# A change to a kernel

A Trainium2 kernel in raw Bass. Each change is traced through the code before it is run; then its result is given, and at the end why.

## The inputs

From the reference program:

~~~python
D_MODEL = 1024
BATCH = 1
SEQ = 256
DEPTH = 2
HEAD_DIM = 64
MIX_WIDTH = D_MODEL
MOBA_HEADS = 6
MLSTM_HEADS = 4
SWA_Q_HEADS = 6
SWA_KV_HEADS = 2
MOBA_WIDTH = MOBA_HEADS * HEAD_DIM
MLSTM_WIDTH = MLSTM_HEADS * HEAD_DIM
SWA_Q_WIDTH = SWA_Q_HEADS * HEAD_DIM
SWA_KV_WIDTH = SWA_KV_HEADS * HEAD_DIM
MOBA_BLOCK = 256
MOBA_TOPK = 3
MOBA_Q_CHUNK = 64
MLSTM_CHUNK = 64
CONV_WIDTH = 4
SWA_WINDOW = 128
ROPE_THETA = 10000.0
D_FF = 4 * D_MODEL
NORM_EPS = 1e-6
IN_SPLITS = (MOBA_WIDTH, MOBA_WIDTH, MOBA_WIDTH, SWA_Q_WIDTH, SWA_KV_WIDTH, SWA_KV_WIDTH, 2 * MLSTM_WIDTH, MLSTM_WIDTH, MLSTM_WIDTH, MLSTM_HEADS, MLSTM_HEADS)
IN_WIDTH = sum(IN_SPLITS)
GRID_W = 64
CTX_LEN = 256
N_Q_HEADS = 8
N_KV_HEADS = 2
GQA_GROUP = N_Q_HEADS // N_KV_HEADS
ATTN_WIDTH = N_Q_HEADS * HEAD_DIM
KV_WIDTH = N_KV_HEADS * HEAD_DIM
CONV_GROUPS = 4
CONV_WIDTH_2 = CONV_GROUPS * 64
CONV_K = 3
FOURIER_GROUPS = 4
FOURIER_GROUP_DIM = 64
N_BRANCHES = 3
D_FF_2 = 4 * D_MODEL
Q_BLOCK = 128
def setup_inputs(seed=0):
    out = dict(first_inputs(seed))
    for name, value in second_inputs(seed + 1).items():
        if name != "x":
            out[name + "_2"] = value
    return out
def setup_inputs(seed=0):
    import zlib
    import numpy as np
    out = dict(_drawn_inputs(seed))
    spreads = {}
    factors = {'conv_b': 4.109,
     'igate_b': 41.654,
     'mlstm_norm': 4.577,
     'moba_q_norm': 8.0,
     'moba_k_norm': 8.0,
     'swa_q_norm': 8.0,
     'swa_k_norm': 8.0,
     'swa_sinks': 3.645,
     'ctx_2': 8.0,
     'c_ctx_2': 3.045,
     'b_mod_2': 4.688,
     'g_norm1_2': 4.441,
     'g_norm2_2': 3.526,
     'g_q_2': 8.0,
     'g_k_2': 8.0}
    for name, (base, spread) in spreads.items():
        noise = np.random.default_rng([zlib.crc32(name.encode()), seed]).standard_normal(out[name].shape)
        drawn = base * np.exp(spread * noise) if base else spread * noise
        out[name] = __import__('jax').numpy.asarray(drawn.astype(out[name].dtype))
    for name, factor in factors.items():
        out[name] = (out[name] * factor).astype(out[name].dtype)
    return out
~~~

## The kernel

This version passes the check below. Parts that the changes do not touch are left out, as marked.

~~~python
from contextlib import ExitStack
from itertools import islice
import numpy as np
import concourse.bass as bass
from concourse import mybir
F32 = mybir.dt.float32
F32R = mybir.dt.float32r
ALU = mybir.AluOpType
ACT = mybir.ActivationFunctionType
AX_X = mybir.AxisListType.X
P = 128
D = 1024
KT = D // P
S = 256
NT = S // P
DEPTH = 2
# ... lines 17 to 46 left out
MOD_K = 11
MERGE_BANK = (0, 1, 3, 4)
GATE_EVACS = (3, 3, 4, 6, 7, 8)
# ... lines 50 to 55 stand in the diff
    around = 0
    def __init__(self, c, groups, step=1, around=False):
        self.around = Slot.around if around else None
        Slot.around += around
        self.c, self.here, self.step, self.n = c, groups > 0, step, 2 * groups
        self.g, self.groups = Slot.made, groups
        self.set = Slot.sets
        Slot.made += groups
        Slot.sets += self.here
        self.next = c + self.n
    def at(self, j):
        return self.c + self.step * j + (self.around is not None and j >= 2)
    def first_weights(self):
        return self.c + 2 if self.around is not None else self.next
    def uses(self):
        return 3 if self.around is not None else 1
class Layer:
    def __init__(self, l):
        c = LAYERS[-1].end if l else 0
        self.m_in = Slot(c, 2 * (l > 0), around=l > 0)
        self.c_in = self.m_in.next
        self.m_o = Slot(self.c_in + 11, 4)
        self.c_o = self.m_o.next
        self.c_mlp = self.c_o + 4
        self.end = self.c_mlp + 32
LAYERS = []
for _l in range(DEPTH):
    LAYERS.append(Layer(_l))
class Pass:
    def __init__(self, p):
        self.p, self.layer, self.stream = p, (0, 0, 1)[p], (1, 0, 0)[p]
        mini = p == 2
        self.mini = mini
        self.c = (PASSES[-1].end if p else LAYERS[-1].end) + mini
# ... lines 90 to 96 stand in the diff
        self.end = self.c_mlp + 32 + self.m_mlp.n
        self.g = GR1 * DEPTH + GR2 * p + mini
        self.u = UC1 * DEPTH + UC2 * p
        self.t = 10 * DEPTH + 4 * p + 4 * mini
        self.src = SRC1 * DEPTH + p + mini
        self.norm = 2 * DEPTH + p + mini
        self.pow = 5 * DEPTH + 4 * p + 2 * mini
        self.mlp = DEPTH + p
        self.qk = p + mini
        self.att = 16 * p
    def ck(self, k):
        return self.c_in + k + min(max(k - MOD_K, 0), self.m_o.n)
# ... lines 109 to 116 left out
TAIL_BANK = 4
C_AT = 6
# ... lines 119 to 125 stand in the diff
NTH = {c: i for i, c in enumerate(SPLITS)}
class Early:
    def __init__(self, q, mini):
        self.q, self.stream = q, 1 if mini else q.stream
        self.src, self.t, self.norm, self.pow = ((q.src - 1, q.t - 4, q.norm - 1, q.pow - 2) if mini else
                                                 (q.src, q.t, q.norm, q.pow))
EARLY = {DEPTH - 1: Early(PASSES[0], False), PASSES[0].mlp: Early(PASSES[1], False), PASSES[1].mlp: Early(PASSES[2], True)}
WITH_GATES = [k.m_in.first_weights() for k in LAYERS]
STEPS1 = 10
NORM_STEPS = [STEPS1 * l for l in range(DEPTH)]
K_ID, K_ONE, K_TRI = 0, 128, 256
K_M = 384
K_R1 = K_M + 512
# ... lines 139 to 151 stand in the diff
    t[:, K_M + 128:K_M + 256] = causal
    t[:, K_M + 256:K_M + 384] = window
# ... lines 154 to 160 left out
    for at, a in ((K_R1, ang), (K_R2, ang2)):
        for f, fn in enumerate((np.cos, np.sin)):
            v = fn(a.astype(np.float32)).astype(np.float32).reshape(NT, P, 32)
            for n in range(NT):
                t[:, at + f * 64 + n * 32:at + f * 64 + n * 32 + 32] = v[n]
    k = np.arange(S)
    w = 2 * np.pi * ((k[:, None] * k[None, :]) % S) / S
    for f, fn in enumerate((np.cos, np.sin)):
# ... lines 169 to 173 left out
    for f, v in enumerate((np.cos(w) / 8.0, -np.sin(w) / 8.0)):
        for b in range(2):
            t[b * 64:b * 64 + 64, K_BD + f * 128 + b * 64:K_BD + f * 128 + b * 64 + 64] = v
    return t
def build(nc, a, out):
    with ExitStack() as ctx:
        at = [16512]
        def sb(name, shape, dt=F32, where=None):
            size = 4 * int(np.prod(shape[1:]))
            offset = at[0] if where is None else where
            if where is None:
                at[0] += (size + 31) // 32 * 32
            return nc.alloc_sbuf_tensor_at(name, shape, dt, offset=offset)
        def sem(name):
            return ctx.enter_context(nc.semaphore(name))
# ... lines 189 to 192 left out
        X = sb("X", [P, NT, D])
# ... lines 194 to 198 left out
        at_z = at[0]
        Z = sb("Z", [P, NT, ZW])
        QKT = sb("QKT", [P, NSL // 2, S])
        GN = sb("GN", [P, DEPTH, 4, DH])
        at[0] = at_z + 32768
        at_pm = at[0]
        PM = sb("PM", [P, 2, 512])
        at_pt = at[0]
        PTS = sb("PTS", [P, 2, 512])
        CT = sb("CT", [P, K_W])
        PAR = sb("PAR", [P, 256])
        MOD = sb("MOD", [P, DEPTH, 48, 2])
        MN = sb("MN", [P, DEPTH, ML_H * DH])
        IFB = sb("IFB", [P, DEPTH, 2 * ML_H])
        SK = sb("SK", [P, DEPTH, SWA_H])
        NSK = sb("NSK", [P, DEPTH, SWA_H])
        GQ2 = sb("GQ2", [P, DEPTH, 2, DH])
        C32 = sb("C32", [P, KT, C_AT + 32])
# ... lines 217 to 233 left out
        RR = sb("RR", [P, NT, 4])
        DEN = sb("DEN", [P, NT, 4])
# ... lines 236 to 244 stand in the diff
        XP = sb("XP", [P, 4, S + 3])
        CV = sb("CV", [P, 4, S])
        ME = sb("ME", [P, 3, ML_H, P])
        at_ptm = at[0]
        PTM = sb("PTM", [P, 3, ML_H, P])
        V65 = sb("V65", [P, NT, ML_H, DH + 1], F32, at_yn + 4 * (MOBA_H + ML_H) * DH)
        PR0 = sb("PR0", [P, P], F32, at_z)
        PR1 = sb("PR1", [P, P], F32, at_z + 512)
# ... lines 253 to 257 left out
        DG = sb("DG", [P, NT, ML_H, P], F32, at_ptm)
        SG = sb("SG", [P, 4, S], F32, at_ptm)
# ... lines 260 to 265 stand in the diff
        A12 = sb("A12", [P, 2, 2, S], F32, at_yn)
        YT = sb("YT", [P, QH // 2, S], F32, at_yn + 4096)
# ... lines 268 to 270 left out
        DGB = sb("DGB", [P, 8, P], F32, at_z)
        at_end = at[0]
        at[0] = at_scratch
        CTX = sb("CTX", [P, NT, D])
        QK2 = sb("QK2", [P, NT, 12, DH])
        at_qt2 = at[0]
# ... lines 277 to 284 left out
        at[0] = max(at_end, at[0])
        assert at[0] <= nc.sbuf_usable_end, at[0]
        IDM = CT[:, K_ID:K_ID + P]
        ONES = CT[:, K_ONE:K_ONE + P]
        TRI = CT[:, K_TRI:K_TRI + P]
        PS = ctx.enter_context(nc.psum_tensor("PS", [P, 8, 512], F32))
# ... lines 291 to 297 left out
        s_lo = sem("chunk_split_done")
        s_used = sem("chunk_used")
# ... lines 300 to 305 stand in the diff
        s_sel = sem("selector_loaded")
        s_init = sem("pool_constants")
# ... lines 308 to 357 left out
        s_gl = sem("gate_log")
# ... lines 359 to 379 left out
        s_hl = sem("hidden_low")
# ... lines 381 to 417 left out
        s_tv = sem("tile_scaled_by_vector")
        s_dgb = sem("gate_diagonals")
# ... lines 420 to 426 stand in the diff
        gates = nc.dram_tensor("gate_lines", (NG * len(PASSES), D), F32, kind="Internal").ap()
        def tiled(w, l, r, kt, c, n):
            return w[l, r:r + kt * P, c:c + n].rearrange("(a p) n -> p a n", p=P)
        def mlp_chunks(up, down, l):
            for i in range(4):
                for j in (2 * i, 2 * i + 1):
                    for h in range(2):
                        yield tiled(up, l, 0, KT, 512 * j + 256 * h, 256), KT, 256
                for j in (2 * i, 2 * i + 1):
                    for h in range(2):
                        yield tiled(down, l, 512 * j, 4, 512 * h, 512), 4, 512
        def halves(w, l, c):
            for h in range(2):
                yield tiled(w, l, 512 * h, 4, c, 512), 4, 512
# ... lines 441 to 447 stand in the diff
            yield from islice(mods, 2)
            yield tiled(w, l, 0, KT, C_LV + ML_H * DH, LOG), KT, LOG
            yield from mods
            for c in (C_LQK, C_LQK + 256):
                yield tiled(w, l, 0, KT, c, 256), KT, 256
            yield from halves(w, l, 0)
            yield tiled(w, l, 0, KT, 512, 256), KT, 256
            for c in (768, 1280):
                yield from halves(w, l, c)
            yield tiled(w, l, 0, KT, C_LV, 256), KT, 256
            yield from mod_chunks(LAYERS[l].m_o)
            for c in (0, 512):
                yield from halves(a["w_out"], l, c)
            yield from mlp_chunks(a["w_up"], a["w_down"], l)
        def chunk_words(c):
            return KT * LOG if c in WITH_GATES else CW
        def chunks2(q):
            w, l = a["w_in_2"], q.layer
            if q.mini:
                yield tiled(w, l, 0, KT, B_K, 256), KT, 256
            mods = mod_chunks(q.m_in)
            yield from islice(mods, 2 if q.m_in.around is not None else 4)
            yield tiled(w, l, 0, KT, 0, 256), KT, 256
            yield from mods
            for c in (256, 512, B_F):
                yield tiled(w, l, 0, KT, c, 256), KT, 256
            yield from halves(w, l, B_Q)
            yield tiled(w, l, 0, KT, B_K, 256), KT, 256
            mods = mod_chunks(q.m_o)
            for k in range(7, 19):
                yield tiled(w, l, 512 * ((k - 7) % 2), 4, B_G + 512 * ((k - 7) // 2), 512), 4, 512
                if k >= MOD_K:
                    yield from islice(mods, 1)
# ... lines 481 to 513 left out
        def probs(h):
            return PM[:, h % 2, 0:384] if h // 2 % 2 == 0 else PMB[:, h % 2, 0:384]
# ... lines 516 to 520 left out
        def _(sp):
            for t in range(NT):
                sp.dma_start(X[:, t, :], a["x"][0, P * t:P * t + P, :]).then_inc(s_xin[t], 16)
            def const(dst, src):
                sp.dma_start(dst, src).then_inc(s_cst, 16)
            def small_parameters():
# ... lines 527 to 532 left out
                sp.dma_start(IFB[:, :, 0:4], a["igate_b"].partition_broadcast(P)).then_inc(s_ifb, 16)
                sp.dma_start(IFB[:, :, 4:8], a["fgate_b"].partition_broadcast(P)).then_inc(s_ifb, 16)
            def load(c, src, kt, n):
                if c >= RAW_N:
                    sp.wait_ge(s_used, c - RAW_N + 1 + HL_N)
                dst = RAW[:, c % RAW_N, 0:kt * n].rearrange("p (a n) -> p a n", a=kt)
                sp.dma_start(dst, src).then_inc(s_raw[c % RAW_N], 16)
            n_row = [0]
            def rows(dst, src):
                sp.dma_start(dst, src.partition_broadcast(P)).then_inc(s_row, 16)
                n_row[0] += 1
            def parameter_rows():
                sp.dma_start(CT[:, K_M:K_W], a["constants"][:, K_M:K_W]).then_inc(s_row, 16)
                for i, name in enumerate(("moba_q_norm", "moba_k_norm", "swa_q_norm", "swa_k_norm")):
                    rows(GN[:, :, i, :], a[name])
                rows(MN[:, :, :], a["mlstm_norm"].rearrange("l h d -> l (h d)"))
# ... lines 549 to 557 stand in the diff
                    if c == ROWS_AFTER:
                        parameter_rows()
                        assert n_row[0] + 1 == N_ROWS
                    if c == LAYERS[-1].c_mlp:
                        sp.wait_ge(s_src, SRC1 * l + 3)
# ... lines 563 to 569 stand in the diff
                sp.dma_start(GTB[:, :], gates[n].partition_broadcast(P)).then_inc(s_gtb, 16)
            for q in PASSES:
                for k, (src, kt, n) in enumerate(chunks2(q)):
                    c = q.c - q.mini + k
                    if c == q.ck(18):
                        gate_to_dram(NG * q.p, 0)
# ... lines 576 to 581 stand in the diff
        def _(pool):
            nc.gpsimd.memset(NHALF[:, :], -0.5)
            nc.gpsimd.memset(XP[:, :, 0:3], 0.0).then_inc(s_init, 1)
            pool.wait_ge(s_init, 1)
            def rsqrt(n, width, at=0):
                pool.wait_ge(s_ms, n + 1)
                nc.gpsimd.tensor_tensor(RS[:, at:at + width], MS[:, at:at + width], NHALF[:, 0:width],
                                        ALU.pow).then_inc(s_rs, 1)
            for l in range(DEPTH):
# ... lines 591 to 595 left out
                for j, width in enumerate((8, 2 * (NQK - 12), 8, 2)):
                    rsqrt(5 * l + 1 + j, width)
            pool.wait_ge(s_src, SRC1 * DEPTH - 1)
            nc.gpsimd.memset(CXP[:, :, 0:1], 0.0)
            nc.gpsimd.memset(CXP[:, :, S + 1:S + 2], 0.0).then_inc(s_pad, 1)
            for q in PASSES:
                if q.mini:
                    rsqrt(q.pow - 2, 2)
                    rsqrt(q.pow - 1, 2)
                for j, width in enumerate((2 * KVH if q.mini else 2, 2 * (QH + KVH))):
# ... lines 606 to 609 left out
        def _(act):
# ... lines 611 to 613 left out
            def link(ins):
                chain[0] += 1
                ins.then_inc(s_av, 1)
                act.wait_ge(s_av, chain[0])
            def const(dst, src):
                act.dma_start(dst, src).then_inc(s_cst, 16)
            act.dma_start(CT[:, 0:K_M], a["constants"][:, 0:K_M]).then_inc(s_ct, 16)
            for name, row, n in (("ln1", 0, 16), ("ln2", 16, 16), ("g_norm1_2", 32, 16), ("g_norm2_2", 48, 16)):
                const(PR0[row:row + n, :], a[name].rearrange("l (k p) -> (l k) p", p=P))
            def parameters():
                act.wait_ge(s_par, 1)
                cast(PAR[:, 0:120], PS[:, 2, 0:120])
                cast(PAR[:, 128:236], PS[:, 2, 128:236]).then_inc(s_parc, 1)
                act.wait_ge(s_parc, 1)
            def silu_c():
                nc.scalar.activation(SGC[:, :], PAR[:, 64:80], ACT.Sigmoid).then_inc(s_cs, 1)
# ... lines 630 to 651 left out
            def high(n, scale=None, shift=None, steps=range(4)):
                for s in steps:
# ... lines 654 to 664 left out
                    for j in range(2):
                        last = nc.scalar.activation(out[:, j, :],
                                                    PS[:, norm_bank(n, s), 256 * j:256 * j + 256], ACT.Identity,
                                                    scale=scale(2 * s + j),
# ... lines 669 to 682 left out
            def rows_out(m, bank, chunks=True):
                if m.here:
                    if m.around is None:
                        act.wait_ge(s_used, m.at(m.n - 1) + 1 + HL_N)
                    else:
                        act.wait_ge(s_mset, m.around + 1)
                    cast(ROWS[:, :], PS[:, bank, :]).then_inc(s_mrow, 1)
# ... lines 690 to 692 left out
            def mlp(q, c, u, late=NO_SLOT):
                e = EARLY.get(q)
                for i in range(4):
                    for j in range(8):
                        if j < 4 and wide(i, j):
                            b = wide_banks(j)
                            act.wait_ge(s_used, c + 8 * i + j + late.n + 1 + HL_N)
                            act.wait_ge(s_hl, 16 * q + 4 * i + j - 1)
# ... lines 701 to 707 left out
                        if e and i == 3 and j == 5:
                            act.wait_ge(s_hl, 16 * q + 16)
                            act.wait_ge(s_scl, 2 * e.q.layer + 1)
# ... lines 711 to 726 left out
            for l in range(DEPTH):
# ... lines 728 to 758 left out
                nc.scalar.activation(GT1[:, :, :], GT1[:, :, :], ACT.Ln, bias=1.0).then_inc(s_gl, 1)
                for k in range(8):
# ... lines 761 to 785 left out
                    if k == 6:
# ... lines 787 to 791 left out
                        nc.scalar.activation(GT2[:, :, :], GT2[:, :, :], ACT.Exp, scale=-1.0).then_inc(s_exm, 1)
# ... lines 793 to 831 left out
                def rows_kept():
                    act.wait_ge(s_used, L.m_o.at(L.m_o.n - 1) + 1 + HL_N)
# ... lines 834 to 879 left out
                gain = lambda k: PAR[:, 16 + 8 * l + k:17 + 8 * l + k]
# ... lines 881 to 886 left out
                mlp(l, L.c_mlp, u0 + 2)
            def keys_out(qk, j, ctx, bank):
                act.wait_ge(s_qt2, j + 1)
# ... lines 890 to 896 stand in the diff
                last.then_inc(s_dgb, 1)
            def gate_rows(n, banks):
# ... lines 899 to 902 left out
            def gate_line(q, n, bank, factor):
                act.wait_ge(s_gk, NG * q.p + n + 1)
# ... lines 905 to 911 stand in the diff
                    cast(AH[:, 4 * b:4 * b + 4, 128 * t:128 * t + 128],
                         PS[:, 6 + b, :].rearrange("p (a n) -> p a n", a=4)).then_inc(s_th, 1)
            def normed_high(q, t, scale, shift):
                act.wait_ge(s_tt, q.tile(1, t, 0) + 1)
                for j in range(4):
                    last = nc.scalar.activation(TMP[:, 0, 128 * j:128 * j + 128], PS[:, 6, 128 * j:128 * j + 128],
                                                ACT.Identity, scale=scale(j), bias=shift(j))
# ... lines 919 to 924 left out
            def last_high(q, scale, shift):
                for g in range(4):
# ... lines 927 to 929 left out
                    else:
                        act.wait_ge(s_tt, q.tile(1, 1, g) + 1)
                        for j in range(2):
                            last = nc.scalar.activation(part[:, j, :], PS[:, q.turn_banks()[g], 128 * j:128 * j + 128],
                                                        ACT.Identity, scale=scale(2 * g + j), bias=shift(2 * g + j))
                        link(last)
                    cast(AH[:, 2 * g:2 * g + 2, 128:256], part).then_inc(s_th, 1)
            def tile_squares(q, t, R):
                for half in range(2):
                    act.wait_ge(s_mx, 4 * q.p + 2 * t + half + 1)
                    cols = slice(512 * half, 512 * half + 512)
                    last = nc.scalar.activation(YN[:, t, cols], R[:, t, cols], ACT.Square, scale=D ** -0.5,
                                                accum_out=SSQ[:, half, t:t + 1])
                last.then_inc(s_ms2, 1)
            for q in PASSES:
                c0, g0, R = q.c_in, q.g, CTX if q.stream else X
                n = 256 if q.stream else 512
                def pair(v0):
# ... lines 948 to 954 left out
                    for v in (v0, v0 + 1):
                        h, t = head_tile(v)
                        act.wait_ge(s_r2, q.att + v + 1)
                        nc.scalar.activation(probs2(v, n), probs2(v, n), ACT.Identity,
                                             scale=RN2[:, h, t:t + 1]).then_inc(s_e2, 1)
# ... lines 960 to 1056 left out
                act.wait_ge(s_scl, 2 * q.layer + 2)
# ... lines 1058 to 1067 left out
            for half in range(2):
                cols = slice(512 * half, 512 * half + 512)
                if half:
                    act.wait_ge(s_lxa, DEPTH + len(PASSES))
# ... lines 1072 to 1079 left out
        def _(dve):
            chain = [0]
            def link(ins):
                chain[0] += 1
                ins.then_inc(s_dv, 1)
                dve.wait_ge(s_dv, chain[0])
            tt, ts, stt = nc.vector.tensor_tensor, nc.vector.tensor_scalar, nc.vector.scalar_tensor_tensor
# ... lines 1087 to 1097 left out
            def norm(n, m, src):
                dve.wait_ge(s_ss, n + 1)
                stt(MS[:, 0:2], SSQ[:, 0, :], EPS, SSQ[:, 1, :], ALU.add, ALU.add).then_inc(s_ms, 1)
# ... lines 1101 to 1104 left out
            def low(n, scale=None, shift=None, steps=range(4)):
                first = n - steps[0] if n - steps[0] in NORM_STEPS else n
                for s in steps:
                    d, bank = 2 * s, norm_bank(first, s)
# ... lines 1109 to 1146 left out
            def inverse_variance(n, m):
                dve.wait_ge(s_ss, n + 1)
                stt(MS[:, 0:2], SSQ[:, 0, :], EPS, SSQ[:, 1, :], ALU.add, ALU.add).then_inc(s_ms, 1)
                dve.wait_ge(s_rs, m + 1)
                tt(VAR[:, :], RS[:, 0:NT], RS[:, 0:NT], ALU.mult).then_inc(s_src, 1)
            def add_last(c, q, res=X, gate=None, g=None, var=None, norm_next=False):
                cols = slice(512, 1024)
                for t in range(NT):
# ... lines 1155 to 1166 left out
                    else:
                        last = stt(res[:, t, cols], src, var[:, t:t + 1], res[:, t, cols], ALU.mult, ALU.add)
                    last.then_inc(s_gfree if t else s_lxa, 1)
                    if norm_next and t == 0:
                        dve.wait_ge(s_ssf, q + 2)
                        stt(MS[:, 0:1], SSQ[:, 0, 0:1], EPS, SSQ[:, 1, 0:1], ALU.add, ALU.add).then_inc(s_msf, 1)
            def add_group(c, half, res=X, gate=None, g=None, var=None):
# ... lines 1174 to 1182 left out
                for t in range(NT):
                    if var is None:
                        last = tt(res[:, t, cols], src[t], res[:, t, cols], ALU.add)
                    else:
                        last = stt(res[:, t, cols], src[t], var[:, t:t + 1], res[:, t, cols], ALU.mult, ALU.add)
# ... lines 1188 to 1190 left out
                    for j in js:
                        ahead(m.c + j)
# ... lines 1193 to 1199 stand in the diff
                                                       parts[:, :, 2 * j:2 * j + 2, :], AX_X, ALU.add)
                    link(last)
                    n = 4 * m.groups
# ... lines 1203 to 1212 stand in the diff
                dve.wait_ge(s_scl, 2 * l + n + 1)
            def mlp(q, c, u, m, later=None):
                e = EARLY.get(q)
                for i in range(4):
                    for j in range(8):
# ... lines 1218 to 1225 left out
                        if e and i == 2 and j == 4:
                            if e.stream:
                                norm_scales(e.q.layer, 0)
# ... lines 1229 to 1233 left out
                        if j < 4:
# ... lines 1235 to 1237 left out
                            if wide(i, j):
                                link(stt(U2[:, j % 2, :], U2[:, j % 2, :], 0.0, RL[:, j % 2, :], ALU.max, ALU.mult))
                            else:
                                stt(U2[:, j % 2, :], PS[:, 4 + (u + j) % 2, :], 0.0, RL[:, j % 2, :], ALU.max,
                                    ALU.mult).then_inc(s_ufree, 1)
                                dve.wait_ge(s_ufree, u + 4 * i + j + 1 + 2)
# ... lines 1244 to 1251 stand in the diff
                                                    ALU.mult, ALU.add, SSQ[:, 1, t:t + 1]))
                dve.wait_ge(summed, 1)
                stt(MS[:, t:t + 1], SSQ[:, 0, t:t + 1], EPS, SSQ[:, 1, t:t + 1], ALU.add, ALU.add).then_inc(mean, 1)
            for t, (rstd, normed) in enumerate(((s_rsf, s_srcf), (s_rs, s_src))):
# ... lines 1256 to 1262 left out
            low(0, lambda k: PAR[:, k:k + 1])
            for c in range(1, SPLIT_LEAD):
                split(c)
            for l in range(DEPTH):
                L = LAYERS[l]
                c0, g0, u0, t0, h0 = L.c_in, GR1 * l, UC1 * l, STEPS1 * l, 12 * l
                if l:
# ... lines 1270 to 1272 left out
                    stt(MS[:, 1:2], SSQ[:, 0, 1:2], EPS, SSQ[:, 1, 1:2], ALU.add, ALU.add).then_inc(s_ms, 1)
                    dve.wait_ge(s_rs, 5 * l + 1)
                    ts(YN[:, 1, :], X[:, 1, :], RS[:, 1:2], None, ALU.mult).then_inc(s_src, 1)
                    low(t0, lambda k: PAR[:, 8 * l + k:8 * l + k + 1])
# ... lines 1277 to 1282 left out
                def first_squares():
                    dve.wait_ge(s_sqa, l + 1)
                    link(nc.vector.tensor_reduce(MS[:, 32:48].rearrange("p (t h) -> p t h", t=NT), QK[:, :, 0:8, :], AX_X,
# ... lines 1286 to 1332 left out
                def gates():
                    dve.wait_ge(s_gfree, g0 + 3)
                    link(tt(G8[:, :, :], Z[:, :, Z_GATE:ZW], IFB[:, l:l + 1, :].to_broadcast((P, NT, 8)), ALU.add))
                    stt(GT1[:, :, :], f, -1.0, f, ALU.mult, ALU.min).then_inc(s_ga, 1)
                    dve.wait_ge(s_gl, l + 1)
                    stt(GT2[:, :, :], f, 0.0, GT1[:, :, :], ALU.min, ALU.subtract).then_inc(s_lf, 1)
# ... lines 1339 to 1490 left out
                tt(YN[:, :, MOBA_H * DH:(MOBA_H + ML_H) * DH], HM[:, :, :],
                   MN[:, l:l + 1, :].to_broadcast((P, NT, ML_H * DH)), ALU.mult).then_inc(s_src, 1)
# ... lines 1493 to 1542 left out
            def merge_step(q, t, n):
# ... lines 1544 to 1551 left out
                stt(dst, ga, 1.0, PS[:, MERGE_BANK[q.step(t, n) % 4], :], ALU.add, ALU.mult).then_inc(s_mf, 1)
# ... lines 1553 to 1600 left out
            def tile_norm(q, t, R):
                dve.wait_ge(s_ms2, 2 * q.p + t + 1)
                stt(MS[:, t:t + 1], SSQ[:, 0, t:t + 1], EPS, SSQ[:, 1, t:t + 1], ALU.add, ALU.add).then_inc(s_ms, 1)
# ... lines 1604 to 1721 left out
        def _(pe):
# ... lines 1723 to 1829 left out
            def first_features(c, u, ts, free):
# ... lines 1831 to 1836 left out
                for j in range(2):
                    feature_part(c + j, 4 + (u + j) % 2, 0, range(4, KT), ts if j == 0 else None)
                    feature_part(c + j, 4 + (u + j) % 2, 1, range(KT)).then_inc(s_used, 1)
# ... lines 1840 to 1866 left out
            def group(g, c, n=512):
# ... lines 1868 to 1884 left out
            def mod_chunk(m, j, bank, signal=True):
                c, at = m.at(j), C_AT - 2 * (j // 2)
                pe.wait_ge(s_raw[c % RAW_N], 16 * (c // RAW_N + 1))
                for k in range(4):
                    last = mm(PS[32 * k:32 * k + 32, bank, :], C32[:, 4 * (j % 2) + k, at:at + 32],
# ... lines 1890 to 1894 left out
            def turn_rows(rows, bank):
                for k in range(4):
                    last = nc.tensor.transpose(PS[:, bank, 128 * k:128 * k + 128], rows[:, 128 * k:128 * k + 128], IDM)
                last.then_inc(s_mcol, 1)
            def mod_columns(m, bank, rows=ROWS):
                if m.here:
                    pe.wait_ge(s_mrow, m.set + 1)
                    turn_rows(rows, bank)
            def mod_done(m):
                if m.here:
                    pe.wait_ge(s_modc, m.g + m.groups)
            def mlp(q, c, u, m, ts, free=None, tiles=None):
                e = EARLY.get(q)
                if free:
                    first_features(c, u, ts, free)
                for i in range(4):
                    for j in range(2 if free and i == 0 else 0, 4):
# ... lines 1912 to 1917 left out
                                         ts if first else None, tiles if first else None, 1 + m.n if first else 1)
                        if i == 0 and j == 1:
# ... lines 1920 to 1925 stand in the diff
                        b = j // 2
                        pe.wait_ge(s_hl, 16 * q + 4 * i + 2 * b + 2)
# ... lines 1928 to 1933 left out
            for l in range(DEPTH):
                L = LAYERS[l]
                c0, g0, u0, t0, h0 = L.c_in, GR1 * l, UC1 * l, STEPS1 * l, 12 * l
# ... lines 1937 to 1942 left out
                tokens_out(L.m_in.first_weights(), 2, KT, LOG, AH, AL, True, True, t0, half=l == 0, uses=L.m_in.uses())
# ... lines 1944 to 2131 left out
                mod_columns(L.m_o, TAIL_BANK, ROWS4)
# ... lines 2133 to 2140 left out
                pe.wait_ge(s_modc, L.m_o.g + 4)
# ... lines 2142 to 2144 left out
                mlp(l, L.c_mlp, u0 + 2, NO_SLOT, t0 + 6, g0 + 10)
            def turn_heads(n, steps):
                for j, (h, bank) in enumerate(steps):
                    pe.wait_ge(s_qc2, n + (2 if len(steps) == 1 else j + 1 if j < 2 else 2))
                    for k in range(2):
                        for t in range(NT):
                            last = nc.tensor.transpose(PS[:, bank, 256 * k + 128 * t:256 * k + 128 * t + 128],
# ... lines 2152 to 2154 left out
            def gate_rows(n, banks):
                pe.wait_ge(s_dgb, n + 1)
                for j in range(2):
                    last = mm(PS[:, banks[j], :], ONES, DGB[:, 4 * j:4 * j + 4, :].rearrange("p k n -> p (k n)"),
# ... lines 2159 to 2167 stand in the diff
                arrived(c)
                hi, lo = slot(c, kt, D if b < 2 else 512)
# ... lines 2170 to 2174 left out
                elif step % 16 == 2:
                    pe.wait_ge(s_modc, q.m_o.g + q.m_o.groups)
# ... lines 2177 to 2219 left out
            for q in PASSES:
# ... lines 2221 to 2351 left out
                if q.m_mlp.here:
                    pe.wait_ge(s_mf, 16 * q.p + 13)
# ... lines 2354 to 2359 stand in the diff
                pe.wait_ge(s_nt, 2 * q.p + 2)
                last_transposes(q)
                pe.wait_ge(s_mf, 16 * q.p + 16)
                idle_products(4 + (q.u + 1) % 2, 512, 128)
                mlp(q.mlp, q.c_mlp, q.u + 3, q.m_mlp, None, tiles=q.tile(1, 1, 0))
N_CONST, N_ROWS = 10, 9
INPUTS = ["x", "ln1", "w_in", "conv_w", "conv_b", "igate_b", "fgate_b", "mlstm_norm", "moba_q_norm", "moba_k_norm",
          "swa_q_norm", "swa_k_norm", "swa_sinks", "w_out", "ln2", "w_up", "w_down", "c_2", "ctx_2", "c_ctx_2",
          "w_mod_2", "b_mod_2", "g_norm1_2", "g_norm2_2", "w_in_2", "w_conv_2", "g_q_2", "g_k_2", "w_conv_out_2",
          "w_four_out_2", "w_attn_out_2", "w_o_2", "w_ff1_2", "w_ff2_2"]
def kernel(**inputs):
    import concourse.bacc as bacc
    from concourse.bass_utils import run_bass_kernel_spmd
# ... lines 2373 to 2384 left out
~~~

## The check

Each version is built for the chip and then run in the instruction-level simulator with its race detector on. The run must end, and the outputs must be finite and agree with the reference within bounds. A version can fail by a data race, a semaphore race, a deadlock, NaN or inf, wrong values, a read of memory that it has not written, or a refusal by the build. The simulator fills memory that was never written with NaN and refuses most reads of bytes that still belong to an earlier tile.

## Change 1, to the kernel above

~~~diff
--- before.py
+++ after.py
@@ -50,6 +50,10 @@
 UC2 = 19
 N_F, N_Q, N_K, N_V = 0, 256, 768, 896
 M_SH, M_SC, M_GT = (0, 24), (8, 32), (16, 40)
+OFF = ((12, (0, 1)), (13, (0, 1))), ((16, (0,)), (17, (0,)), (18, (0,))), ((19, (0,)), (20, (0,)), (21, (0,)))
+WM_N, WM_LEAD = 3, 3
+def group_of(n):
+    return n if n < 12 else n + 2 if n < 14 else n + 8
 class Slot:
     made = 0
     sets = 0
@@ -90,7 +94,7 @@
         self.m_in = Slot(self.c, 2 * (p != 1), around=p == 0)
         self.mod_bank = 2 if mini else 0
         self.c_in = self.m_in.next
-        self.m_o = Slot(self.c_in + 12, 2 if mini else 3, 2)
+        self.m_o = Slot(self.c_in + 12, 0, 2)
         self.c_o = self.c_in + 23 + self.m_o.n
         self.c_mlp = self.c_o + 4
         self.m_mlp = Slot(self.c_mlp + 1, not mini)
@@ -119,7 +123,20 @@
 PASSES = []
 for _p in range(3):
     PASSES.append(Pass(_p))
-assert Slot.made == DEPTH * 12
+assert Slot.made + sum(len(m) for m in OFF) == DEPTH * 12
+class Half:
+    def __init__(self, x, m, y):
+        self.x, self.h = x, y % 4
+        self.group, self.streams = OFF[m][y // 4]
+        self.mlp, self.at = m, 8 * (y // 4 + 3 - len(OFF[m])) + 4 + y % 4
+    def sums(self):
+        return [self.group - (12 if self.group < 14 else 14) + 8 * s for s in self.streams]
+HALVES = []
+for _m, _groups in enumerate(OFF):
+    for _y in range(4 * len(_groups)):
+        HALVES.append(Half(len(HALVES), _m, _y))
+HALF_AT = {(_h.mlp, _h.at): _h for _h in HALVES}
+NSUM = 10
 NO_SLOT = Slot(0, 0)
 MOD_AT = frozenset(m.at(j) for k in LAYERS + PASSES for m in ((k.m_in, k.m_o) if k in LAYERS else (k.m_in, k.m_o, k.m_mlp)) for j in range(m.n))
 SPLITS = [c for c in range(PASSES[-1].end) if c not in MOD_AT]
@@ -139,13 +156,15 @@
 K_R2 = K_R1 + 128
 K_CL = K_R2 + 128
 K_BD = K_CL + 2 * S
-K_W = K_BD + 256
+K_SEL = K_BD + 256
+K_W = K_SEL + 32
 def shape_constants():
     t = np.zeros((P, K_W), np.float32)
     i = np.arange(P)
     t[:, K_ID:K_ID + P] = np.eye(P)
     t[:, K_ONE:K_ONE + P] = 1.0
     t[:, K_TRI:K_TRI + P] = i[:, None] <= i[None, :]
+    t[:, K_SEL:K_SEL + 32] = i[:, None] % 32 == i[None, 0:32]
     low = np.float32(-1e30)
     causal = np.where(i[None, :] > i[:, None], low, 0)
     window = np.where(i[None, :] <= i[:, None], low, 0)
@@ -236,9 +255,11 @@
         SCL = sb("SCL", [P, DEPTH, 2, KT, 2])
         NM2 = sb("NM2", [P, QH, 2])
         SM2 = sb("SM2", [P, QH, 2])
-        GROW = sb("GROW", [8, 2, P])
+        GROW = sb("GROW", [8, 1, P])
+        RED = sb("RED", [P, NSUM, 16])
         RN2 = sb("RN2", [P, QH, 2])
         PMB = sb("PMB", [P, 2, 512])
+        ACC = PMB
         at_scratch = at[0]
         QK = sb("QK", [P, NT, NSL, DH])
         HM = sb("HM", [P, NT, ML_H * DH], F32, at_scratch)
@@ -260,6 +281,7 @@
         SO = sb("SO", [P, NT, ML_H * DH], F32, at_ptm)
         HIDH = sb("HIDH", [P, 2, 4, S], F32R, at_z)
         HIDL = sb("HIDL", [P, 2, 4, S], F32R, at_z + 8192)
+        WM = sb("WM", [P, WM_N, 2, 512], F32, at_z + 16384)
         GA = sb("GA", [P, NT, 3 * D], F32, at_z)
         ZN = sb("ZN", [P, NT, 1024], F32, at_z + 24576)
         M2 = sb("M2", [P, NT, D], F32, at_z + 24576)
@@ -300,6 +322,10 @@
         s_gfree = sem("group_evacuated")
         s_ufree = sem("ubank_evacuated")
         s_mrow = sem("mod_rows_copied")
+        s_wm = [sem(f"mod_half_loaded{i}") for i in range(WM_N)]
+        s_wmf = sem("mod_half_free")
+        s_msum = sem("mod_sums_turned")
+        s_modv = sem("mod_sums_copied")
         s_mcol = sem("mod_columns")
         s_modc = sem("mod_copied")
         s_c4 = sem("silu_c_padded")
@@ -420,7 +446,7 @@
         s_gt = sem("gate_rows")
         s_gtc = sem("gate_rows_copied")
         s_gk = sem("gate_columns_turned")
-        s_gl = sem("gate_lines_copied")
+        s_gln = sem("gate_lines_copied")
         s_gd = sem("gate_lines_in_dram")
         s_gtb = sem("gate_rows_spread")
         NG = 2 if False else 1
@@ -441,7 +467,7 @@
         def mod_chunks(m):
             if m.here:
                 for j in range(m.g, m.g + m.groups):
-                    yield from halves(a["w_mod_2"], j // 12, 512 * (j % 12))
+                    yield from halves(a["w_mod_2"], group_of(j) // 12, 512 * (group_of(j) % 12))
         def chunks1(l):
             w = a["w_in"]
             mods = mod_chunks(LAYERS[l].m_in)
@@ -549,9 +575,18 @@
                 rows(SK[:, :, :], a["swa_sinks"])
                 for i, name in enumerate(("g_q_2", "g_k_2")):
                     rows(GQ2[:, :, i, :], a[name])
+            def mod_half(q, at):
+                h = HALF_AT.get((q, at - WM_LEAD))
+                if h:
+                    sp.wait_ge(s_hl, 16 * q + 1)
+                    if h.x >= WM_N:
+                        sp.wait_ge(s_wmf, h.x - WM_N + 1)
+                    sp.dma_start(WM[:, h.x % WM_N, :, :],
+                                 tiled(a["w_mod_2"], 1, 256 * h.h, 2, 512 * (h.group - 12), 512)).then_inc(s_wm[h.x % WM_N], 16)
             for l in range(DEPTH):
                 for k, (src, kt, n) in enumerate(chunks1(l)):
                     c = LAYERS[l].m_in.c + k
+                    mod_half(l, c - LAYERS[l].c_mlp)
                     load(c, src, kt, n)
                     if c == 0:
                         small_parameters()
@@ -563,7 +598,7 @@
                         sp.wait_ge(s_mcol, LAYERS[l].m_o.set + 1)
                         sp.dma_start(CTX[:, :, :], a["ctx_2"][0].rearrange("(t p) d -> p t d", p=P)).then_inc(s_ctx, 16)
             def gate_to_dram(n, at):
-                sp.wait_ge(s_gl, n + 1)
+                sp.wait_ge(s_gln, n + 1)
                 sp.dma_start(gates[n].rearrange("(k p) -> k p", p=P), GROW[:, at, :]).then_inc(s_gd, 16)
             def gate_spread(n):
                 sp.wait_ge(s_gd, 16 * n + 16)
@@ -576,6 +611,7 @@
                     if c == q.c_o + 1:
                         sp.wait_ge(s_s2, q.att + 16)
                         gate_spread(NG * q.p)
+                    mod_half(q.mlp, c - q.c_mlp - q.m_mlp.n)
                     load(c, src, kt, n)
             sp.wait_ge(s_out, 48)
         @block.gpsimd
@@ -890,7 +926,7 @@
                 cast(KTB[:, :, S * ctx:S * ctx + S],
                      PS[:, bank, :].rearrange("p (a n) -> p a n", a=2)).then_inc(s_qc2, 1)
             def gate_diagonals(q):
-                act.wait_ge(s_modc, 12 * q.layer + 12)
+                act.wait_ge(s_modc, 16 if q.layer else 12)
                 for k in range(8):
                     last = nc.scalar.activation(DGB[:, k, :], IDM, ACT.Identity,
                                                 scale=MOD[:, q.layer, M_GT[1] + k, q.stream:q.stream + 1])
@@ -905,7 +941,7 @@
                 if q.p:
                     act.wait_ge(s_gd, 16 * (NG * (q.p - 1) + n + 1))
                 nc.scalar.activation(GROW[:, n, :], PS[0:8, bank, 0:P], ACT.Identity,
-                                     scale=factor).then_inc(s_gl, 1)
+                                     scale=factor).then_inc(s_gln, 1)
             def merged_high(q, t):
                 for b in range(2):
                     act.wait_ge(s_tt, q.tile(0, t, b) + 1)
@@ -1193,7 +1229,7 @@
             def mod_out(m, bank):
                 if m.here:
                     dve.wait_ge(s_mcol, m.set + 1)
-                    l, k = m.g // 12, 4 * (m.g % 12)
+                    l, k = group_of(m.g) // 12, 4 * (group_of(m.g) % 12)
                     parts = PS[:, bank, :].rearrange("p (c b r) -> p c r b", c=4, b=4)
                     for j in range(m.groups):
                         last = nc.vector.tensor_reduce(MOD[:, l, k + 4 * j:k + 4 * j + 4, :],
@@ -1203,10 +1239,45 @@
                     mod = MOD[:, l, k:k + n, :]
                     tt(mod, mod, PAR[:, 128 + 48 * l + k:128 + 48 * l + k + n].unsqueeze(2).to_broadcast((P, n, 2)),
                        ALU.add).then_inc(s_modc, m.groups)
+            def mod_half(q, at):
+                h = HALF_AT.get((q, at))
+                if not h:
+                    return
+                dve.wait_ge(s_wm[h.x % WM_N], 16 * (h.x // WM_N + 1))
+                if h.x:
+                    dve.wait_ge(s_wmf, h.x)
+                for k in range(2):
+                    for s in h.streams:
+                        w, c = WM[:, h.x % WM_N, k, :], C32[:, 2 * h.h + k, C_AT + s:C_AT + s + 1]
+                        if h.h == 0 and k == 0:
+                            last = ts(ACC[:, s, :], w, c, None, ALU.mult)
+                        else:
+                            last = stt(ACC[:, s, :], w, c, ACC[:, s, :], ALU.mult, ALU.add)
+                    if h.h == 3 or k == 0:
+                        link(last)
+                if h.h == 3:
+                    for s in h.streams:
+                        last = nc.vector.transpose(WM[:, h.x % WM_N, s, :], ACC[:, s, :])
+                    link(last)
+                    for s, at in zip(h.streams, h.sums()):
+                        last = nc.vector.tensor_reduce(RED[:, at, :], WM[:, h.x % WM_N, s, :].rearrange("p (c q) -> p c q", q=32),
+                                                       AX_X, ALU.add)
+                last.then_inc(s_wmf, 1)
+            def mod_sums(bank):
+                dve.wait_ge(s_msum, 1)
+                for at, n, k, s in ((0, 2, 0, 0), (2, 6, 16, 0), (8, 2, 0, 1)):
+                    last = tt(MOD[:, 1, k:k + 4 * n, s], PS[:, bank, S + 4 * at:S + 4 * at + 4 * n],
+                              PAR[:, 176 + k:176 + k + 4 * n], ALU.add)
+                last.then_inc(s_modv, 1)
             def norm_scales(l, n):
-                dve.wait_ge(s_modc, 12 * l + 4 + 6 * n)
-                g = PAR[:, 32 + 16 * n + 8 * l:40 + 16 * n + 8 * l].unsqueeze(2).to_broadcast((P, KT, 2))
-                last = stt(SCL[:, l, n, :, :], MOD[:, l, M_SC[n]:M_SC[n] + 8, :], 1.0, g, ALU.add, ALU.mult)
+                if l:
+                    dve.wait_ge(s_modv, 1)
+                    dve.wait_ge(s_modc, 14)
+                else:
+                    dve.wait_ge(s_modc, 4 + 6 * n)
+                w = 1 if l and n else 2
+                g = PAR[:, 32 + 16 * n + 8 * l:40 + 16 * n + 8 * l].unsqueeze(2).to_broadcast((P, KT, w))
+                last = stt(SCL[:, l, n, :, 0:w], MOD[:, l, M_SC[n]:M_SC[n] + 8, 0:w], 1.0, g, ALU.add, ALU.mult)
                 if n == 0:
                     last = ts(GQ2[:, l, 0, :], GQ2[:, l, 0, :], ISC, None, ALU.mult)
                 last.then_inc(s_scl, 1)
@@ -1244,8 +1315,12 @@
                             dve.wait_ge(s_hh, 16 * q + 4 * i + j + 1)
                             tt(HIDL[:, j // 2, cols:cols + 2, :].rearrange("p a n -> p (a n)"),
                                U2[:, j % 2, :], hid.bitcast(F32), ALU.subtract).then_inc(s_hl, 1)
+                        if j > 3:
+                            mod_half(q, 8 * i + j)
                         if i == 0 and j == 1:
                             mod_out(m, 0)
+                        if i == 0 and j == 1 and q == PASSES[1].mlp:
+                            mod_sums(1)
             for t, (summed, mean) in enumerate(((s_ssf, s_msf), (s_ss, s_ms))):
                 dve.wait_ge(s_xin[t], 16)
                 link(nc.vector.tensor_tensor_reduce(YN[:, t, 512:D], X[:, t, 512:D], X[:, t, 512:D], 1.0 / D, 0.0,
@@ -1920,6 +1995,8 @@
                             mod_columns(m, 0)
                         if i == 0 and j == 2:
                             mod_done(m)
+                    if i == 0 and q == PASSES[1].mlp:
+                        pe.wait_ge(s_modv, 1)
                     if i == 0 and q >= DEPTH:
                         pe.wait_ge(s_gtc, q - DEPTH + 1)
                     for j in range(4):
@@ -2159,9 +2236,18 @@
                               start=True, stop=True)
                 last.then_inc(s_gt, 1)
             def gate_turned(q, n, bank):
-                pe.wait_ge(s_modc, 12 * q.layer + 6 * n + 6)
+                if q.layer:
+                    pe.wait_ge(s_modv, 1)
+                else:
+                    pe.wait_ge(s_modc, 6)
                 nc.tensor.transpose(PS[0:8, bank, 0:P], MOD[:, q.layer, M_GT[n]:M_GT[n] + 8, q.stream],
                                     IDM).then_inc(s_gk, 1)
+            def mod_sums_turned(bank):
+                pe.wait_ge(s_wmf, len(HALVES))
+                for e in range(4):
+                    last = mm(PS[32 * e:32 * e + 32, bank, S:S + 4 * NSUM], CT[:, K_SEL:K_SEL + 32],
+                              RED[:, :, :].rearrange("p s (c e) -> p e s c", e=4)[:, e, :, :], start=True, stop=True)
+                last.then_inc(s_msum, 1)
             def merge_tile(q, t, n):
                 b, half = divmod(n, 2)
                 c, kt = q.ck((19, 19, 20, 20, 21, 22)[n]), 2 if b < 2 else 4
@@ -2354,6 +2440,8 @@
                     for j in range(2):
                         mod_chunk(q.m_mlp, j, 0, False)
                 pe.wait_ge(s_mf, 16 * q.p + 15)
+                if q.p == 1:
+                    mod_sums_turned(1)
                 gate_rows(q.p, (2, 3))
                 if q.mini:
                     idle_products(1, 512, 512)
~~~

### Trace

1. Hunks in order.
- Constants: `OFF`, `WM_N, WM_LEAD = 3, 3`, `group_of`.
- Pass: `m_o` drops from 3/3/2 groups to 0.
- `Half`, `HALF_AT`, `NSUM = 10`, and a changed assert.
- Constants tensor gains `K_SEL`, 32 columns.
- SBUF: `GROW` shrinks to one line, `RED` is added, `ACC = PMB`, `WM` at `at_z + 16384`.
- Semaphores `s_wm[3]`, `s_wmf`, `s_msum`, `s_modv`; `s_gl` for gate lines becomes `s_gln`.
- `mod_chunks` uses `group_of`.
- SP: `mod_half` loads before chunk loads.
- ACT: `gate_diagonals` waits 16 or 12 on `s_modc`.
- DVE: `mod_out` indices, `mod_half`, `mod_sums(1)`, `norm_scales`.
- PE: a wait on `s_modv`, `gate_turned`, `mod_sums_turned(1)` into bank 1 columns 256 to 295.

2. Does the group count balance? Layers make 0+4+2+4 = 10. Passes make 2+1, 0+1, 2+0 = 6, so `Slot.made` is 16. `OFF` holds 2+3+3 = 8, and 16+8 = 24 = `DEPTH * 12`. Slot numbers 0 to 11 keep their groups, 12 and 13 become 14 and 15, and 14 and 15 become 22 and 23. `OFF` supplies 12, 13 and 16 to 21. Every group occurs once.

3. `s_modc` reaches 4, 6, 10, 12, 13, 14, 16. Layer 0 scales wait 4 and 10, unchanged. Layer 1 scales wait 14, which covers groups 14 and 15; the rest comes by `s_modv`. `gate_diagonals` waits 16 for groups 22 and 23. `gate_turned` waits `s_modv` for groups 16 and 17. The waits cover their data.

4. Sum slots: groups 12 and 13 give 0, 1 for stream 0 and 8, 9 for stream 1; groups 16 to 21 give 2 to 7. `mod_sums` copies `(0, 2, 0, 0), (2, 6, 16, 0), (8, 2, 0, 1)`, matching columns 0 to 7, 16 to 39 and 0 to 7. Stream 1 of columns 16 to 39 is absent, but `norm_scales` uses width 1 for `l and n`, and the mini pass has stream 0. Consistent.

5. Arithmetic of a half: `C32[:, 2 * h.h + k, C_AT + s]` pairs with row block `256 * h.h + 128k`. After the 32×32 block transpose and a sum over q, partition 32a+i, column c holds the sum over quadrant a of column 32c+i. `K_SEL` adds the four quadrants; output partition 32e+m, column c' is column 128c'+32e+m. That is the column layout that `MOD` wants. `RED` is [128, 10, 16], and the matmul moves 40 columns, output 32 partitions at starts 0, 32, 64, 96. These starts are column tiles that the Trainium skill's TensorE page allows.

6. Do dependent DVE operations wait? The k = 0 result is linked before k = 1 reads `ACC`; the next half waits `s_wmf, h.x`; for h = 3 the transpose and the reduce are each preceded by `link(last)`. Closed.

7. Does SP block too early? The load for `h.at` is issued when `at - WM_LEAD == h.at`, so before chunk 7 for at = 4 and chunk 15 for at = 12. The wait `s_hl, 16 * q + 1` needs the first hidden part, whose up weights are chunk 0, and chunks 0 to 3 are all issued earlier. Slot reuse: x = 3 waits `s_wmf >= 1`, done by DVE at an earlier step. The last is at = 23, issued at chunk 26 of 32. The depth of `RAW` is not printed; no cycle is visible on the printed lines.

8. `mod_sums_turned` waits `s_wmf, 32`; `HALVES` counts 8+12+12 = 32, all within `mlp` 0 to 2, and it stands in pass 1, after `PASSES[0].mlp` = 2. DVE's `mod_sums(1)` follows in the next mlp at i = 0, j = 1; `pe.wait_ge(s_modv, 1)` stands before the i = 0 down products. Users of bank 1 around there are in left-out lines.

9. `s_gln`: earlier both `sem` calls bound the name `s_gl`, so log and lines shared a counter. Now the Ln increments `s_gl`, and `gate_line` increments `s_gln`, awaited at n+1. `GROW[:, n, :]` is called with index 0 as `NG` is 1. An improvement in order, with no loss.

10. What else lives in the bytes of `WM`? It is 3 × 2 × 512 × 4 = 12288 bytes, from `at_z + 16384` to `at_z + 28672`. The region is laid out as `Z`, then `QKT`, then `GN`, and after that `at[0] = at_z + 32768`. `HIDH` and `HIDL` end exactly at 16384; `GA` reaches further but is a tensor of the passes, after both layers.

11. `GN` is [P, 2, 4, 64], 2048 bytes, the head-norm gains of both layers. It is loaded by `rows(GN[:, :, i, :], a[name])` in `parameter_rows()`, which runs once, at `c == ROWS_AFTER`; `n_row[0] + 1 == N_ROWS` with 9 confirms one set of rows. So the layer 1 half of `GN` must survive layer 0's MLP.

12. Where does it lie? `ZW` and `NSL` are defined in left-out lines, so an estimate only. `QK` holds the query and key heads apart: 6+6+6+2 = 20, hence `QKT` is at least 10 × 1024 = 10240 bytes. `XP` holds the mLSTM q/k input. `Z` then needs values, the mLSTM output gate and gates: 384+128+256+256+8 = 1032 columns, 8256 bytes. `GN` would begin near 18496 and end near 20544, inside slot 0 of `WM` (16384 to 20480) and slot 1. For it to escape, `Z` plus `QKT` must be at least 28672 bytes, some 10000 more than the named contents.

13. Run it: `mlp` 0 has halves x = 0 to 7, at 12 to 15 and 20 to 23. Slot 0 takes x = 0, 3, 6 by DMA, and x = 3 also writes the transposed `ACC` there. All run before layer 1 starts. Nothing reloads `GN`, so layer 1 scales its queries and keys by modulation weights. These are finite values.

14. Is that a race first? The DMA waits `s_hl`, incremented by DVE after layer 0's attention, and layer 1's work follows the MLP whose DVE stream itself waits on `s_wm`. The overwrite is ordered, so a detector has nothing to report.

15. `ACC = PMB`: probabilities of the layer and the pass are consumed before the MLP hidden products, and each group's accumulation ends inside one mlp. Slot 2 overlaps `ZN`/`M2` only from 24576, after the transposes the MLP depends on. No further fault on the printed lines.

16. Weighing: the sums, counters and layouts agree. The one fault is the placement of `WM` over `GN` during layer 0's MLP, certain on every schedule if the estimate of step 12 holds. The forecast is finite but wrong outputs, from layer 1's q/k norm gains; the remaining doubt is the unseen `ZW` and `NSL`.

Verdict before the run: it gives wrong values (chance of passing: 22 in 100).

### Result

The version passed the check. It also gave the right result on a Trainium2 chip.

## Why change 1 passed

A near version failed with a data race:

~~~text
RaceCondition: Single-core race (core 0)
READ(GROW_91) without proper synchronization with prior op WRITE(GROW_91) which is Activation instruction #453, but this READ is only synchronized with Activation instructions through #450. The current op is SDMA packets on HWDGE queue of SP (qSPDynamicHW) engines 0,1,2,3,4,5,6,7 (#176 on engine 0).
Prior Instruction I-1879 : ACT Activation wait:S[gate_columns_turned]>=1 out=[dt.float32@GROW_91_set:[[128, 8], [1, 128]]] in=[dt.float32@PS_set+2048:[[4096, 8], [1, 128]], 0, 0.5, 0] func=ActivationFunctionType.Identity  update:S[gate_lines_copied]++1
[cut]
~~~

From that version to this one:

~~~diff
--- before.py
+++ after.py
@@ -447,5 +447,5 @@
         s_gtc = sem("gate_rows_copied")
         s_gk = sem("gate_columns_turned")
-        s_gl = sem("gate_lines_copied")
+        s_gln = sem("gate_lines_copied")
         s_gd = sem("gate_lines_in_dram")
         s_gtb = sem("gate_rows_spread")
@@ -599,5 +599,5 @@
                         sp.dma_start(CTX[:, :, :], a["ctx_2"][0].rearrange("(t p) d -> p t d", p=P)).then_inc(s_ctx, 16)
             def gate_to_dram(n, at):
-                sp.wait_ge(s_gl, n + 1)
+                sp.wait_ge(s_gln, n + 1)
                 sp.dma_start(gates[n].rearrange("(k p) -> k p", p=P), GROW[:, at, :]).then_inc(s_gd, 16)
             def gate_spread(n):
@@ -942,5 +942,5 @@
                     act.wait_ge(s_gd, 16 * (NG * (q.p - 1) + n + 1))
                 nc.scalar.activation(GROW[:, n, :], PS[0:8, bank, 0:P], ACT.Identity,
-                                     scale=factor).then_inc(s_gl, 1)
+                                     scale=factor).then_inc(s_gln, 1)
             def merged_high(q, t):
                 for b in range(2):
@@ -1267,5 +1267,5 @@
                 dve.wait_ge(s_msum, 1)
                 for at, n, k, s in ((0, 2, 0, 0), (2, 6, 16, 0), (8, 2, 0, 1)):
-                    last = tt(MOD[:, 1, k:k + 4 * n, s], PS[:, bank, 4 * at:4 * at + 4 * n],
+                    last = tt(MOD[:, 1, k:k + 4 * n, s], PS[:, bank, S + 4 * at:S + 4 * at + 4 * n],
                               PAR[:, 176 + k:176 + k + 4 * n], ALU.add)
                 last.then_inc(s_modv, 1)
@@ -2246,5 +2246,5 @@
                 pe.wait_ge(s_wmf, len(HALVES))
                 for e in range(4):
-                    last = mm(PS[32 * e:32 * e + 32, bank, 0:4 * NSUM], CT[:, K_SEL:K_SEL + 32],
+                    last = mm(PS[32 * e:32 * e + 32, bank, S:S + 4 * NSUM], CT[:, K_SEL:K_SEL + 32],
                               RED[:, :, :].rearrange("p s (c e) -> p e s c", e=4)[:, e, :, :], start=True, stop=True)
                 last.then_inc(s_msum, 1)
~~~

The place that could most easily break is the hand-off of `GROW` from ACT to the SP DMA. Both `s_gl = sem("gate_log")` and a later `s_gl = sem(...)` bind one name, so in the near version the two layers' `ACT.Ln` activations also count on `gate_lines_copied`. `sp.wait_ge(s_gl, n + 1)` asks for 1 at n = 0, and layer 0's Ln has already given it.

The message shows exactly that: ACT #453 writes `GROW_91` with `update:S[gate_lines_copied]++1`, yet the SP read is ordered only through ACT #450. Here `s_gln` is raised by `gate_line` alone, so `sp.wait_ge(s_gln, n + 1)` holds the DMA for its own line. The rule comes from code and message together: a counting wait orders only what its count can prove.

The kernel before the change had the same shared name and passed. Likely its load waits covered the write. With `m_o` of three groups, `ck(18)` lay six chunks later, behind later `s_used` values; `Slot(self.c_in + 12, 0, 2)` removes those six. That explanation is not run separately. The near version also put the sums at other columns of bank 1; the message does not speak of that.

The trace in hindsight. Step 12 went wrong. It gave `Z` 1032 columns and 8256 bytes on the assumption that queries and keys go only to `QK`. `IN_SPLITS` sums to 2824; without the 512 mLSTM q/k columns that go to `XP`, 2312 remain, and 2 × 2312 × 4 is 18496 bytes. With the step's own 10240 for `QKT`, `GN` starts at 28736, 64 bytes past the end of `WM` at 28672, and ends at 30784, inside 32768. This layout is likely rather than printed, but it fits the widths, and both the simulator and the chip gave right values. Steps 13 and 16 fall with it: the passing version does not have the overwrite they named.

Step 9 saw the shared counter but called its split only an improvement. It did not run the old wait at n = 0, where the Ln increments already meet it, nor ask what the move of `ck(18)` takes away.

To carry over. When a change removes chunks and so moves a DMA earlier, recount which increments can meet its semaphore wait, and look for one Python name bound to two semaphores. Before calling a new overlay an overlap, size the region's tenants from the printed widths.
